# A change to a kernel

A Trainium2 kernel in raw Bass. Each change is traced through the code before it is run; then its result is given, and at the end why.

## The inputs

From the reference program:

~~~python
D_MODEL = 1024
BATCH = 1
SEQ = 1024
DEPTH = 2
DEC_BATCH = 8
DEC_SEQ = 8
PAST_LEN = 1024
PAGE_SIZE = 128
N_A = (DEPTH + 1) // 2
N_C = DEPTH // 2
HD = 64
H_A = (D_MODEL // 2) // HD
KVH = 2
HPG = H_A // KVH
L_CMP = 32
L_SEL = 64
N_SEL = 8
WINDOW = 512
ROPE_THETA = 10000.0
Q_BLOCK = 128
FORCE_BONUS = 1.0e4
NEG_INF = -1.0e30
TINY = 1.0e-30
C_B = D_MODEL // 2
CONV_W = 31
D_C = D_MODEL
POOL_WINDOWS = (2, 4, 8, 16)
N_POOL_GROUPS = 4
G_C = D_C // N_POOL_GROUPS
POOL_HIST = max(POOL_WINDOWS) - 1
D_FF = int(math.ceil(8 * D_MODEL / 3 / 256)) * 256
ALPHA = (2 * DEPTH) ** 0.25
BETA = (8 * DEPTH) ** -0.25
Q_COLS = H_A * HD
KV_COLS = KVH * HD
GATE_COLS = 3 * H_A
IN_A = Q_COLS + 6 * KV_COLS + GATE_COLS + 2 * C_B
OUT_A = Q_COLS + C_B
kernel_name = 'nsa_conformer_pool_deepnorm_step'
~~~

The reference program's inputs, by name, type and shape:

~~~text
x_prompt: float32 [1, 1024, 1024]
x_sample: float32 [8, 8, 1024]
cache_kv: float32 [1, 80, 128, 4, 2, 64]
state_win: float32 [1, 8, 512, 2, 2, 64]
state_conv: float32 [1, 8, 30, 512]
state_pool: float32 [1, 8, 15, 1024]
page_table: int32 [8, 8]
w_in_a: float32 [1, 1024, 2328]
w_cmp_k: float32 [1, 32, 64, 64]
pe_cmp_k: float32 [1, 32, 64]
w_cmp_v: float32 [1, 32, 64, 64]
pe_cmp_v: float32 [1, 32, 64]
conv_w: float32 [1, 31, 512]
conv_b: float32 [1, 512]
conv_ln_g: float32 [1, 512]
conv_ln_b: float32 [1, 512]
w_out_a: float32 [1, 1024, 1024]
w_in_c: float32 [1, 1024, 1024]
w_grp_c: float32 [1, 4, 256, 256]
scale_c: float32 [1, 1024]
w_out_c: float32 [1, 1024, 1024]
ln1_g: float32 [2, 1024]
ln1_b: float32 [2, 1024]
ln2_g: float32 [2, 1024]
ln2_b: float32 [2, 1024]
w1: float32 [2, 1024, 2816]
w3: float32 [2, 1024, 2816]
w2: float32 [2, 2816, 1024]
~~~

## The kernel

This version passes the check below. Parts that the changes do not touch are left out, as marked.

~~~python
from contextlib import ExitStack
import concourse.bass as bass
from concourse import mybir
F32 = mybir.dt.float32
F32R = mybir.dt.float32r
I32 = mybir.dt.int32
ACT = mybir.ActivationFunctionType
ALU = mybir.AluOpType
AX = mybir.AxisListType
P = 128
D = 1024
KT = D // P
NP_TOK = 1024
SB, SS = 8, 8
T = NP_TOK + SB * SS
CH = 364
NCH = 3
TP = CH * NCH
LAST = NP_TOK - 2 * CH
HD, G, R = 64, 2, 4
QT_N = NP_TOK // P
CW = 31
CT = 4
UEP = CW - 1 + NP_TOK
UES = CW - 1 + SS
UEW = UEP + SB * UES
FT = 22
FG = FT // 2
NB = 32
PAGES = 8
JOB = 32
BATCH = 8
NPOOL = 80
BIG = 1.0e30
TINY = 1.0e-30
EPS = 1e-5
SCALE = HD ** -0.5
ALPHA = 4 ** 0.25
# ... lines 39 to 44 stand in the diff
PUW = PUP + SB * PUS
IN_ORDER = ["ks", "kw", "gb0", "ga0", "kc", "vc", "vs", "gb1", "ga1", "vw", "gb2", "ga2",
            "q0", "q1", "gb3", "ga3", "q2", "q3", "gl"]
KV_AT = {"kc": 0, "vc": 1, "ks": 2, "vs": 3, "kw": 4, "vw": 5}
N_IN = len(IN_ORDER)
N_FFN = 3 * FT
# ... lines 51 to 62 left out
PR_CW, PR_CB, PR_CG, PR_CN = 0, CT * CW, CT * CW + 4, CT * CW + 8
PR_SC = PR_CN + 4
PR_LN = PR_SC + 8
PR_N = PR_LN + 64
# ... lines 67 to 76 left out
SC_N = SC_SIN + NB * (1 + SB) + 3
def build(nc, xT, wst, params, consts, att_c, smp_c, cosT, sinT, pe_t, cw_k, cw_v, hist_c, hist_p, invc,
# ... lines 79 to 81 left out
    def place(name, shape, dt, at):
        return nc.alloc_sbuf_tensor_at(name, shape, dt, offset=at)
    def size(*dims):
        n = 4
        for d in dims:
            n *= d
        return -(-n // 32) * 32
# ... lines 89 to 96 left out
    r_f = base[0]
# ... lines 98 to 103 left out
    RAW = place("RAW", [P, RING, 1024], F32, r_w)
    WH = place("WH", [P, RING, 1024], F32R, r_w + size(RING, 1024))
    WL = place("WL", [P, RING, 1024], F32R, r_w + 2 * size(RING, 1024))
    CST = place("CST", [P, 3, P], F32, r_c)
    PR = place("PR", [P, PR_N], F32, r_c + size(3 * P))
    ident, ones_d, ones_c = CST[:, 0, :], CST[:, 1, :], CST[:, 2, :]
# ... lines 110 to 118 stand in the diff
    ROT = place("ROT", [P, TP], F32, r_t + 2 * size(TP))
    SG = place("SG", [P, TP], F32, r_t + 3 * size(TP))
    GT = place("GT", [24, TP], F32, r_t + 3 * size(TP))
    PTAB = place("PTAB", [1, 64], I32, r_t + 4 * size(TP))
    GN = place("GN", [P, QT_N, 24], F32, r_t + 4 * size(TP) + 256)
    GNS = place("GNS", [P, 4, 3], F32, r_t + 4 * size(TP) + 256 + size(QT_N * 24))
    MS = place("MS", [P, R, SB * SS], F32, r_t + 4 * size(TP) + 256 + size(QT_N * 24) + 64)
    assert size(P) + r_t + 4 * size(TP) + 256 + size(QT_N * 24) + 64 + 1024 <= end
    def kv(name):
        i = KV_AT[name]
        return KV4[:, i, :] if i < 4 else KV2[:, i - 4, :]
    PG = place("PG", [P, 2, JOB, P], F32, r_x)
    CWK = place("CWK", [P, 32, P], F32, r_x + size(64, P))
    CWV = place("CWV", [P, 32, P], F32, r_x + size(96, P))
# ... lines 133 to 138 left out
    SMC = place("SMC", [P, SC_N], F32, r_x + 2 * g_bytes + size(24, P))
    assert 2 * g_bytes + size(24, P) + size(SC_N) <= 2 * size(KT, TP)
    VNAT = place("VNAT", [P, 2, QT_N, G, HD + 1], F32, r_y + size(R, TP))
    r_xh, r_xl = r_x + size(4, TP), r_x + size(KT, TP) + size(4, TP)
    QQ = [XH, XL]
    KK = [[place(f"KK{b}{g}", [P, NP_TOK], F32R, r_xh + (2 * b + g) * size(NP_TOK)) for g in range(G)] for b in range(2)]
    QLM = [place("QLM0", [P, R, TP], F32R, r_y), place("QLM1", [P, R, NP_TOK], F32R, r_w)]
    KE = [[place(f"KE{b}{g}", [P, NP_TOK], F32R, r_xl + (2 * b + g) * size(NP_TOK)) for g in range(G)] for b in range(2)]
    KCC = [place(f"KCC{g}", [P, NB], F32R, r_xl + 4 * size(NP_TOK) + g * size(NB)) for g in range(G)]
    assert 4 * size(NP_TOK) + 2 * size(NB) <= size(4, TP) and size(R, NP_TOK) <= size(RING + 1, 1024)
    a = [r_u]
# ... lines 150 to 158 left out
    PB = scratch("PB", [P, 2, 1056])
# ... lines 160 to 164 left out
    ST = scratch("ST", [P, 288])
    assert a[0] <= r_t + 3 * size(TP), (a[0], r_t)
    KR = place("KR", [P, 2, NB * (1 + SB)], F32, a[0] - size(288) - size(256) - size(512) - size(1024))
    f = [r_f]
# ... lines 169 to 180 left out
    UP = place("UP", [P, KT, PUW], F32, r_f)
    s_at = r_f + size(KT, PUW)
    SUM = place("SUM", [P, 2, PUW], F32, s_at)
# ... lines 184 to 186 left out
    SQC = place("SQC", [P, CT, CH], F32, pb_at)
    MX = place("MX", [P, R, MR], F32, pb_at + size(CT, CH))
    CAUSR, FARR, IDR = [place(name, [P, P], F32R, pb_at + size(CT, CH) + size(R * MR) + n * size(P))
                        for n, name in enumerate(("CAUSR", "FARR", "IDR"))]
    OT = place("OT", [P, 2, R * P], F32, pb_at)
    PT = place("PT", [P, 4, R * P], F32, pb_at + size(2, 1056))
    assert size(CT, CH) + size(R * MR) + 3 * size(P) <= size(2, 1056) and size(2, R * P) <= size(CT, CH)
    RSC = place("RSC", [P, NCH, CH], F32, r_t + 3 * size(TP))
    gsc = nc.dram_tensor("gate_bounce", (SB * SS, 24), F32, kind="Internal").ap()
    with ctx:
        PS = ctx.enter_context(nc.psum_tensor("PS", [P, 8, 512], F32))
        def sem(name):
            return ctx.enter_context(nc.semaphore(name))
# ... lines 200 to 209 left out
        set_free = {s: [sem(f"set_free_{s}_{q}") for q in range(2)] for s in ("f0", "f1")}
        hist_loaded = sem("hist_loaded")
        ue_zeroed = sem("ue_zeroed")
        rot_full, rot_free = sem("rot_full"), sem("rot_free")
        sg_full, sg_free, ga_full = sem("sg_full"), sem("sg_free"), sem("ga_full")
        kv_evac = sem("kv_evac")
        roped = sem("roped")
        gated = sem("gated")
        conv_step = sem("conv_step")
# ... lines 219 to 225 stand in the diff
        cmp_acc = sem("cmp_acc")
        att_c_loaded = sem("att_c_loaded")
        smp_c_loaded = sem("smp_c_loaded")
        kr_done = sem("kr_done")
        turned, turned_out = sem("turned"), sem("turned_out")
# ... lines 231 to 249 left out
        q_hi, q_lo, q_zero, q_twice, v_ones = sem("q_hi"), sem("q_lo"), sem("q_zero"), sem("q_twice"), sem("v_ones")
# ... lines 251 to 272 left out
        for n, (m, kind, kb) in enumerate(steps):
# ... lines 274 to 279 left out
        for m in range(N_PH):
# ... lines 281 to 288 left out
            for j, item in enumerate(todo):
# ... lines 290 to 292 left out
        unit_of = {item: u for u, item in enumerate(flow)}
        by_act = [item[0] in ("turn", "rows") for item in flow]
# ... lines 295 to 303 left out
        HIGHS = [(QT[HALF[g], :, 0:NP_TOK], QQ[g][HALF[g], 0:R, 0:NP_TOK]) for g in range(G)] + \
            [(kv(name)[HALF[g], 0:NP_TOK], KE[b][g][HALF[g], :]) for b, name in enumerate(("ks", "kw")) for g in range(G)] + \
            [(KCT[HALF[g], 0:NB], KCC[g][HALF[g], :]) for g in range(G)] + \
            [(ATC[:, AC_CAUS:AC_CAUS + P], CAUSR[:, :]), (ATC[:, AC_WM:AC_WM + P], FARR[:, :]), (ident, IDR[:, :])]
        TWICE = [(QQ[g][HALF[g], 0:R, 0:NP_TOK], QQ[g][HALF[1 - g], 0:R, 0:NP_TOK], g + 1) for g in range(G)] + \
            [(KE[b][g][HALF[g], :], KK[b][g][HALF[g], :], G + 2 * b + g + 1) for b in range(2) for g in range(G)]
        LOWS = [(QT[HALF[g], :, 0:NP_TOK], QQ[g][HALF[g], 0:R, 0:NP_TOK], QLM[g][HALF[g], :, 0:NP_TOK], G) for g in (1, 0)] + \
            [(kv(name)[HALF[g], 0:NP_TOK], KE[b][g][HALF[g], :], KK[b][g][HALF[1 - g], :], G + 2 * b + g + 1)
             for b, name in enumerate(("ks", "kw")) for g in range(G)] + \
# ... lines 313 to 315 left out
        def turns():
            for k, name in enumerate(("vs", "vw")):
                for h in range(2):
                    yield [(kv(name)[:, (4 * h + j) * P:(4 * h + j + 1) * P], P, P) for j in range(4)], \
                        VNAT[:, k, 4 * h:4 * h + 4, :, 0:HD], P
            for k, name in enumerate(("vs", "vw")):
                for h in range(2):
                    yield [(kv(name)[:, NP_TOK + (4 * h + j) * SS:NP_TOK + (4 * h + j + 1) * SS], P, SS)
                           for j in range(4)], VN[:, k, 4 * h:4 * h + 4, :], SS
            for h in range(2):
                yield [(KR[:, 1, NB * (1 + 4 * h + j):NB * (2 + 4 * h + j)], P, NB) for j in range(4)], \
                    VCS[:, 4 * h:4 * h + 4, :], NB
        TURNS = list(turns())
        T_GATE, T_VBD = len(TURNS), len(TURNS) + 1
        N_TURNS = len(TURNS) + 2
        def page_loads(eng, job, part):
            n, b = JOB // 2, job % 2
            for i0 in range(0, n, BATCH):
                at = JOB * b + n * part + i0
                pages = [eng.value_load(PTAB[0:1, at + i:at + i + 1], min_val=0, max_val=NPOOL - 1) for i in range(BATCH)]
# ... lines 336 to 343 stand in the diff
                    eng.dma_start(PG[:, b, n * part + i0 + i, :], cache[bass.ds(page, 1), :, job // 2, :]
                                  .rearrange("a p n -> (a p) n")).then_inc(pg_loaded[b], 16)
        def sample_windows(eng, gi):
            b2 = gi % 2
            eng.dma_start(KWS[b2][:, :, :], swk[2 * gi:2 * gi + 2].rearrange("b p n -> p b n")).then_inc(sp_loaded[b2], 16)
            eng.dma_start(VWS[b2][:, :, :, :], swv[2 * gi:2 * gi + 2].rearrange("b p k n -> p b k n")).then_inc(sp_loaded[b2], 16)
        @block.sync
        def _(sp):
            sp.dma_start(CST[:, :, :], consts).then_inc(c_loaded, 16)
            sp.dma_start(PR[:, :], params).then_inc(c_loaded, 16)
            for k in range(KT):
                sp.dma_start(XRAW[:, k, :], xT[k]).then_inc(x_loaded[k], 16)
            sp.dma_start(COS[:, :], cosT).then_inc(c_loaded, 16)
            sp.dma_start(SIN[:, :], sinT).then_inc(c_loaded, 16)
            for c in range(CT):
                sp.dma_start(UE[:, c, UEP:].rearrange("p (b u) -> p b u", b=SB)[:, :, 0:CW - 1],
                             hist_c[:, c]).then_inc(hist_loaded, 16)
            sp.dma_start(PTAB[:, :], ptab).then_inc(c_loaded, 16)
            def weights(start, n, from_round=0):
                with sp.Fori(from_round, n // RING) as it:
                    for s in range(RING):
                        sp.wait_ge(w_split, it * RING + start + s + 1)
                        sp.dma_start(RAW[:, s, :], wst[bass.ds(it * RING + start + s, 1), :, :]
                                     .rearrange("a p n -> (a p) n")).then_inc(raw_loaded[s], 16)
            weights(0, EARLY, 1)
            sp.wait_ge(c_loaded, 5 * 16)
            for job in range(4):
                page_loads(sp, job, 0)
                if job == 0:
                    sp.wait_ge(gl_done, 1)
                    sp.wait_ge(roped, 6)
                    for n in range(2):
                        sp.dma_start(kvT[2 + n], KV4[:, 2 + n, :]).then_inc(kv_stored, 16)
                        sp.dma_start(kvT[4 + n], KV2[:, n, :]).then_inc(kv_stored, 16)
                    sp.dma_start(gsc.rearrange("t n -> n t"), GT[0:24, NP_TOK:T], allow_slow_non_contiguous=True).then_inc(g_out, 16)
            sp.wait_ge(gated, CT)
            sp.dma_start(convT[:, :, 0, :], UE[:, :, NP_TOK:UEP]).then_inc(kv_stored, 16)
            for c in range(CT):
                sp.dma_start(convT[:, c, 1:, :], UE[:, c, UEP:].rearrange("p (b u) -> p b u", b=SB)
                             [:, :, SS:]).then_inc(kv_stored, 16)
            sp.wait_ge(g_out, 16)
            rows = gsc.rearrange("(gi bb s) (g r br) -> g r bb s gi br", g=G, r=R, bb=2, s=SS)
            for bb in range(2):
                for g in range(G):
# ... lines 388 to 394 stand in the diff
            def sample_pages(gi):
                b2 = gi % 2
                for i0 in range(0, 2 * PAGES, BATCH):
                    at = 2 * PAGES * gi + i0
                    pages = [sp.value_load(PTAB[0:1, at + i:at + i + 1], min_val=0, max_val=NPOOL - 1) for i in range(BATCH)]
                    for i, page in enumerate(pages):
                        sp.dma_start(KVP[b2][:, i0 + i, :, :].rearrange("p k n -> p (k n)"),
                                     cache[bass.ds(page, 1), :, 2:4, :].rearrange("a p k n -> (a p) (k n)")
                                     ).then_inc(sp_loaded[b2], 16)
            sp.wait_ge(job_done, 3)
            sample_pages(0)
            sp.wait_ge(job_done, 4)
            for gi in range(1, 4):
                if gi >= 2:
                    sp.wait_ge(s_pv, 3 * (gi - 1))
                sample_pages(gi)
                sample_windows(sp, gi)
            sp.dma_start(win_old, win_past).then_inc(stored, 16)
            sp.wait_ge(p_v, N_STEPS)
            for k in range(KT):
                sp.dma_start(Y[:, k, :], xT[k]).then_inc(x_again, 16)
            weights(EARLY, N_W - EARLY)
        @block.gpsimd
        def _(pool):
# ... lines 419 to 433 left out
            for src, dst, ready in TWICE:
                pool.wait_ge(q_hi, ready)
                pool.tensor_copy(dst, src.bitcast(F32)).then_inc(q_twice, 1)
# ... lines 437 to 440 left out
        def _(pe):
# ... lines 442 to 513 left out
            def conv_norm():
                for c in range(NCH):
                    mean(CA, ones_c, CT, 0, c)
                for c in range(NCH):
                    var(SQC, ones_c, CT, 0, c)
# ... lines 519 to 523 left out
                wide_mean(L, 0)
                wide_mean(L, 1)
                wide_var(L, 0)
            def norm_rest(L):
                wide_mean(L, 2)
                wide_var(L, 1)
# ... lines 530 to 563 stand in the diff
                mm = pe.transpose(PS[:, turn_bank(T_GATE), i * 24:(i + 1) * 24], GT[0:24, i * P:(i + 1) * P],
                                  ident[0:24, 0:24])
            mm.then_inc(turned, 1)
            pe.wait_ge(turned_out, T_VBD - 1)
            pe.transpose(PS[0:NB, turn_bank(T_VBD), 0:P], KR[:, 1, 0:NB], ident).then_inc(turned, 1)
            pe.wait_ge(turned_out, N_TURNS)
            pe.wait_ge(kct_done, 1)
            pe.wait_ge(smp_c_loaded, 16)
            turn = 0
            for gi in range(4):
                b2 = gi % 2
                def pairs():
                    for bb in range(2):
                        for g in range(G):
                            j = 2 * bb + g
                            at = NP_TOK + (2 * gi + bb) * SS
# ... lines 580 to 583 left out
                for bb, g, rows, feat, q, at in pairs():
                    mm = pe.matmul(PS[rows, 5, 0:NB], q, KCT[feat, NB * (1 + 2 * gi + bb):NB * (2 + 2 * gi + bb)],
# ... lines 586 to 588 left out
                for bb, g, rows, feat, q, at in pairs():
                    pe.matmul(PS[rows, 0, :], q, KWS[b2][feat, bb, :], start=True, stop=True)
                    mm = pe.matmul(PS[rows, 1, 0:SS], q, kv("kw")[feat, at:at + SS], start=True, stop=True)
                mm.then_inc(s_win, 1)
                for bb, g, rows, feat, q, at in pairs():
                    for h in range(2):
                        pe.matmul(PS[rows, 2 + h, :], q, KVP[b2][feat, 8 * bb + 4 * h:8 * bb + 4 * h + 4, 0, :],
                                  start=True, stop=True)
                    mm = pe.matmul(PS[rows, 4, 0:SS], q, kv("ks")[feat, at:at + SS], start=True, stop=True)
                mm.then_inc(s_sel, 1)
                pe.wait_ge(s_pc, gi + 1)
                pe.matmul(PS[:, 5, 64:64 + NB], SMC[:, SC_G:SC_G + P], ST[:, 64:64 + NB], start=True, stop=True).then_inc(s_imp, 1)
                def turned_tiles(src, cols):
# ... lines 602 to 604 left out
                    for n, (lo, hi) in enumerate(cols):
# ... lines 606 to 610 left out
                for bb, g, rows, feat, q, at in pairs():
                    mm = pe.matmul(PS[rows, 7, 0:HD], PTB[0:NB, 0, rows], VCS[:, 2 * gi + bb, feat], start=True, stop=True)
                mm.then_inc(s_pv, 1)
                pe.wait_ge(s_exp, 2 * gi + 1)
                turned_tiles(PB[:, 0, :], [(k * P, k * P + P) for k in range(4)])
# ... lines 616 to 679 left out
            def scores(n):
# ... lines 681 to 684 left out
                if n == first_step[m, WINDOW]:
                    pe.wait_ge(a_act, taken(("rows", m)))
# ... lines 687 to 707 left out
            pe.wait_ge(v_ones, 1)
# ... lines 709 to 722 left out
            pe.wait_ge(cv_lo, CT)
# ... lines 724 to 778 left out
        def _(act):
# ... lines 780 to 793 left out
            act.wait_ge(hist_loaded, 16 * CT)
            for n, name in enumerate(IN_ORDER):
                src = banks(n % 2)
                act.wait_ge(full["in"], n + 1)
                if name in ("ks", "kw") or name[0] == "q":
                    dst = QT[:, int(name[1]), :] if name[0] == "q" else kv(name)
                    act.activation(chunks(dst), src, ACT.Copy).then_inc(rot_full, 1)
# ... lines 801 to 814 left out
                elif name[:2] == "ga":
                    c = int(name[2])
                    act.activation(UE[:, c, CW - 1:CW - 1 + 2 * CH].rearrange("p (c t) -> p c t", c=2), src[:, 0:2, :], ACT.Copy).then_inc(ga_full, 1)
                    act.activation(UE[:, c, CW - 1 + 2 * CH:UEP], src[:, 2, 0:LAST], ACT.Copy).then_inc(ga_full, 1)
                    act.activation(UE[:, c, UEP:].rearrange("p (b u) -> p b u", b=SB)[:, :, CW - 1:],
                                   src[:, 2, LAST:LAST + SB * SS].rearrange("p (b s) -> p b s", b=SB), ACT.Copy).then_inc(ga_full, 1)
                    act.wait_ge(ga_full, 3 * (c + 1))
                elif name == "gl":
                    act.wait_ge(sg_free, CT)
                    act.activation(chunks(GT[0:24, :]), src[0:24], ACT.Sigmoid).then_inc(gl_done, 1)
                    act.wait_ge(gl_done, 1)
                else:
                    act.activation(chunks(kv(name)), src, ACT.Copy).then_inc(kv_evac, 1)
                    act.wait_ge(kv_evac, {"kc": 1, "vc": 2, "vs": 3, "vw": 4}[name])
# ... lines 829 to 851 stand in the diff
            act.wait_ge(vbd_zero, 1)
            for g in range(G):
                for r in range(R):
                    ins = act.activation(VBD[32 * r:32 * r + 32, g, r * HD:(r + 1) * HD],
                                         PS[0:NB, 4 + T_VBD % 2, g * HD:(g + 1) * HD], ACT.Copy)
# ... lines 857 to 860 left out
            for gi in range(4):
                act.wait_ge(s_cexp_in, gi + 1)
                act.activation(ST[:, 32:64], ST[:, 0:32], ACT.Exp, scale=SCALE).then_inc(s_cexp, 1)
                def move(dsts):
                    nonlocal turn
                    act.wait_ge(s_turn, turn + 1)
                    for dst, src in dsts:
                        ins = act.activation(dst, src, ACT.Copy)
                    ins.then_inc(s_turned, 1)
                    turn += 1
                for kind in range(2):
                    act.wait_ge(s_masked, 2 * gi + kind + 1)
                    n = (W_HIST, 8 * P)[kind] + SS
                    act.activation(PB[:, kind, 0:n], PB[:, kind, 0:n], ACT.Exp, bias=ST[:, 200 + kind:201 + kind], scale=SCALE,
# ... lines 875 to 890 left out
            def conv_norm():
# ... lines 892 to 895 left out
                for c in range(NCH):
# ... lines 897 to 899 left out
                    act.activation(SQC[:, :, :], CA[:, :, c * CH:(c + 1) * CH], ACT.Square).then_inc(ln_sq, 1)
# ... lines 901 to 905 left out
            def wide_norm(L, g_at, last=False):
                b = NCH * L
                bias = PR_LN + g_at + KT
# ... lines 909 to 915 left out
                def high(c):
                    for k in range(KT):
                        act.wait_ge(wn_scaled, KT * (b - NCH + c) + k + 1)
                        act.activation(XH[:, k, c * CH:(c + 1) * CH], Y[:, k, c * CH:(c + 1) * CH], ACT.Identity,
                                       bias=PR[:, bias + k:bias + k + 1]).then_inc(wn_hi, 1)
                def whole(c):
                    for k in range(KT):
                        act.wait_ge(wn_scaled if last else wn_lo, KT * ((b - NCH) + c) + k + 1)
                        y = Y[:, k, c * CH:(c + 1) * CH]
                        act.activation(y, y, ACT.Identity, bias=PR[:, bias + k:bias + k + 1]).then_inc(wn_y, 1)
# ... lines 926 to 947 left out
            act.activation(XH[:, 0:4, NP_TOK:T], MS[:, :, :], ACT.Copy).then_inc(ms_hi, 1)
# ... lines 949 to 971 left out
            def move_out(n):
                m, kind, _ = steps[n]
# ... lines 974 to 990 left out
            for c in range(CT):
                act.activation(CA[:, c, :], CA[:, c, :], ACT.Silu).then_inc(cv_act, 1)
            act.wait_ge(cv_act, CT)
            act.wait_ge(p_v, N_STEPS)
            for c in range(CT):
                act.activation(XH[:, 4 + c, :], CA[:, c, :], ACT.Copy).then_inc(cv_hi, 1)
# ... lines 997 to 1024 left out
            for e, m in enumerate(POOL_ORDER):
# ... lines 1026 to 1033 left out
                act.activation(POUT[:, m, 0, :], UP[:, m, NP_TOK:PUP], ACT.Copy).then_inc(up_in, 1)
# ... lines 1035 to 1037 left out
            for e, m in enumerate(POOL_ORDER):
                act.wait_ge(d_done, 2 * (e + 1))
                act.wait_ge(full["inc"], KT)
                act.activation(XH[:, m, 0:NP_TOK], UP[:, m, PH:PUP], ACT.Copy).then_inc(dh_done, 1)
                act.activation(XH[:, m, NP_TOK:T].rearrange("p (b s) -> p b s", b=SB),
                               UP[:, m, PUP:].rearrange("p (b u) -> p b u", b=SB)[:, :, PH:], ACT.Copy).then_inc(dh_done, 1)
            for e, m in enumerate(POOL_ORDER):
                act.wait_ge(full["grp"], 2 * (e // 2) + 2)
                act.activation(chunks(XH[:, m, :]), banks(e % 2), ACT.Identity, scale=PR[:, PR_SC + m:PR_SC + m + 1]).then_inc(zh_done, 1)
# ... lines 1047 to 1055 left out
        def _(dve):
            chain = [0]
            def link(ins):
                chain[0] += 1
                ins.then_inc(dv, 1)
                dve.wait_ge(dv, chain[0])
# ... lines 1062 to 1067 left out
            dve.memset(UE[:, :, 0:CW - 1], 0.0).then_inc(ue_zeroed, 1)
# ... lines 1069 to 1073 left out
            def rope(dst):
                rots[0] += 1
                dve.wait_ge(rot_full, 5 * rots[0])
                dve.tensor_tensor(dst, dst, COS[:, :], ALU.mult).then_inc(dv, 1)
                dve.tensor_tensor(ROT[:, :], ROT[:, :], SIN[:, :], ALU.mult).then_inc(dv, 1)
                chain[0] += 2
                dve.wait_ge(dv, chain[0])
                dve.tensor_tensor(dst, dst, ROT[:, :], ALU.add).then_inc(roped, 1)
                dve.wait_ge(roped, rots[0])
                dve.sem_inc(rot_free, 1)
            def gate(c):
                dve.wait_ge(sg_full, c + 1)
                dve.wait_ge(ga_full, 3 * (c + 1))
                dve.tensor_tensor(UE[:, c, CW - 1:UEP], UE[:, c, CW - 1:UEP], SG[:, 0:NP_TOK], ALU.mult).then_inc(dv, 1)
                s = UE[:, c, UEP:].rearrange("p (b u) -> p b u", b=SB)[:, :, CW - 1:]
                dve.tensor_tensor(s, s, SG[:, NP_TOK:T].rearrange("p (b s) -> p b s", b=SB), ALU.mult).then_inc(dv, 1)
                chain[0] += 2
                dve.wait_ge(dv, chain[0])
                dve.sem_inc(sg_free, 1)
                dve.sem_inc(gated, 1)
# ... lines 1094 to 1110 stand in the diff
            gate(0)
            conv(0, range(CW))
# ... lines 1113 to 1149 stand in the diff
            dve.wait_ge(kct_done, 1)
            dve.wait_ge(turned_out, N_TURNS)
            dve.wait_ge(g_in, 16 * 16)
            for gi in range(4):
                dve.wait_ge(s_cmp, gi + 1)
                if gi:
# ... lines 1156 to 1160 left out
                link(dve.tensor_reduce(ST[:, 191:192], ST[:, 32:64], AX.X, ALU.add))
                link(dve.reciprocal(ST[:, 191:192], ST[:, 191:192]))
                dve.tensor_scalar(ST[:, 64:96], ST[:, 32:64], ST[:, 191:192], None, ALU.mult).then_inc(s_pc, 1)
# ... lines 1164 to 1166 left out
                def masked(kind, parts):
                    for n, (dst, src, mask) in enumerate(parts):
                        link(dve.tensor_tensor_reduce(dst, src, mask, 1.0, -3.0e38, ALU.add, ALU.max, ST[:, 192 + n:193 + n]))
                    link(dve.tensor_tensor(ST[:, 194:195], ST[:, 192:193], ST[:, 193:194], ALU.max))
                    dve.tensor_scalar(ST[:, 200 + kind:201 + kind], ST[:, 194:195], -SCALE, None, ALU.mult).then_inc(s_masked, 1)
                    dve.wait_ge(s_masked, 2 * gi + kind + 1)
                masked(0, [(PB[:, 0, 0:W_HIST], PS[:, 0, :], SMC[:, SC_WM:SC_WM + W_HIST]),
                           (PB[:, 0, W_HIST:W_HIST + SS], PS[:, 1, 0:SS], SMC[:, SC_WM + W_HIST:SC_WM + W_HIST + SS])])
                dve.wait_ge(s_imp, gi + 1)
                link(dve.memset(ST[:, 128:145], 0.0))
                link(dve.tensor_reduce(ST[:, 128:144], PS[:, 5, 64:64 + NB].rearrange("p (b t) -> p b t", t=2), AX.X, ALU.add))
                link(dve.tensor_tensor(ST[:, 128:145], ST[:, 128:145], SMC[:, SC_SB:SC_SB + 17], ALU.add))
                link(dve.max(ST[:, 150:158], ST[:, 128:145]))
                link(dve.match_replace(ST[:, 160:177], ST[:, 150:158], ST[:, 128:145], TAKEN))
                link(dve.tensor_scalar(ST[:, 160:176], ST[:, 160:176], TAKEN, -1.0, ALU.is_equal, ALU.add))
                link(dve.tensor_scalar(ST[:, 160:176], ST[:, 160:176], BIG, None, ALU.mult))
                dve.wait_ge(s_sel, gi + 1)
                masked(1, [(PB[:, 1, 0:8 * P].rearrange("p (b t) -> p b t", t=64),
                            PS[:, 2:4, :].rearrange("p a (b t) -> p (a b) t", t=64),
                            ST[:, 160:176, None].to_broadcast([P, 16, 64])),
                           (PB[:, 1, 8 * P:8 * P + SS], PS[:, 4, 0:SS], SMC[:, SC_NEW:SC_NEW + SS])])
                dve.wait_ge(s_exp, 2 * gi + 2)
                link(dve.reciprocal(ST[:, 204:206], ST[:, 204:206]))
                link(dve.tensor_tensor(ST[:, 204:206], ST[:, 204:206], GNS[:, gi, 2:0:-1], ALU.mult))
                dve.wait_ge(s_pv, 3 * gi + 3)
                o = OC[:, 0, 0, :]
                link(dve.tensor_scalar(o, PS[:, 7, 0:HD], GNS[:, gi, 0:1], None, ALU.mult))
                link(dve.scalar_tensor_tensor(out=o, in0=PS[:, 7, HD:2 * HD], scalar=ST[:, 204:205], in1=o, op0=ALU.mult, op1=ALU.add))
                dve.scalar_tensor_tensor(out=o, in0=PS[:, 7, 2 * HD:3 * HD], scalar=ST[:, 205:206], in1=o, op0=ALU.mult, op1=ALU.add).then_inc(s_mixed, 1)
# ... lines 1196 to 1206 left out
            def conv_norm():
                for c in range(NCH):
                    centre(CA[:, :, c * CH:(c + 1) * CH], CT, 0, c)
                for b in range(2):
                    for g in range(G):
                        dve.tensor_tensor(KE[b][g][HALF[1 - g], :].rearrange("p (k t) -> p k t", t=64),
# ... lines 1213 to 1215 left out
                                          ALU.add if b == SELECTED else ALU.max).then_inc(q_lo, 1)
# ... lines 1217 to 1220 left out
                for c in range(NCH):
                    dve.wait_ge(ln_var, c + 1)
                    dve.tensor_scalar(RSC[:, c, :], PS[:, 3 + c, 0:CH], EPS, None, ALU.add).then_inc(ln_ve, 1)
                dve.wait_ge(ln_cent, NCH)
            def conv_scale(step):
# ... lines 1226 to 1232 left out
                else:
                    for k in range(CT):
                        dve.tensor_scalar(x[:, k, :], x[:, k, :], PR[:, PR_CG + k:PR_CG + k + 1], PR[:, PR_CN + k:PR_CN + k + 1],
                                          ALU.mult, ALU.add).then_inc(dv, 1)
# ... lines 1237 to 1241 left out
            def wide_norm(L, g_at, started=False, last=False):
                b = NCH * L
                gain, bias = PR_LN + g_at, PR_LN + g_at + KT
                def plus_eps(c):
                    dve.wait_ge(ln_var, b + c + 1)
                    dve.tensor_scalar(RS[:, c % 2, :], PS[:, 3 + c, 0:CH], EPS, None, ALU.add).then_inc(ln_ve, 1)
                def scale(c):
# ... lines 1249 to 1251 left out
                    for k in range(KT):
                        y = Y[:, k, c * CH:(c + 1) * CH]
                        dve.scalar_tensor_tensor(out=y, in0=y, scalar=PR[:, gain + k:gain + k + 1], in1=RS[:, c % 2, :],
                                                 op0=ALU.mult, op1=ALU.mult).then_inc(wn_scaled, 1)
                def low(c):
                    dve.wait_ge(wn_scaled, KT * (b - NCH + c + 1))
                    for k in range(KT):
                        at = slice(c * CH, (c + 1) * CH)
                        dve.wait_ge(wn_hi, KT * (b - NCH + c) + k + 1)
                        dve.scalar_tensor_tensor(out=XL[:, k, at], in0=Y[:, k, at], scalar=PR[:, bias + k:bias + k + 1],
                                                 in1=XHf[:, k, at], op0=ALU.add, op1=ALU.subtract).then_inc(wn_lo, 1)
# ... lines 1263 to 1286 left out
            def cmp_scores(m):
# ... lines 1288 to 1290 left out
                dve.tensor_tensor(sc, PS[:, b, 0:P].rearrange("p (r n) -> p r n", r=R),
                                  cma[:, None, :].to_broadcast([P, R, NB]), ALU.add).then_inc(a_dve, 1)
# ... lines 1293 to 1295 left out
            def cmp_probs(m):
# ... lines 1297 to 1303 left out
                dve.tensor_tensor(sc, sc, ST[:, 128:132, None].to_broadcast([P, R, NB]), ALU.mult).then_inc(p_cpc, 1)
# ... lines 1305 to 1331 left out
            def cmp_values(m):
                b = room(("cmpv", m))
                dve.tensor_tensor(OC[:, :, m % G, :], PS[:, b, 0:R * HD].rearrange("p (r d) -> p r d", r=R),
                                  gates(m, 0)[:, :, None].to_broadcast([P, R, HD]), ALU.mult).then_inc(a_dve, 1)
                dve.wait_ge(a_dve, taken(("cmpv", m)))
            def mix(m, kind):
# ... lines 1338 to 1343 left out
                dve.tensor_tensor(t, acc[:, :, HALF[g]], ST[:, 240:244, None].to_broadcast([P, R, HD]), ALU.mult).then_inc(a_dve, 1)
# ... lines 1345 to 1348 left out
                else:
                    dve.tensor_tensor(o, o, t, ALU.add).then_inc(p_mixed, 1)
# ... lines 1351 to 1381 left out
            for c in range(CT):
                dve.wait_ge(cv_hi, c + 1)
                dve.tensor_tensor(XL[:, 4 + c, :], CA[:, c, :], XHf[:, 4 + c, :], ALU.subtract).then_inc(cv_lo, 1)
            out_low(QT_N - 1)
            def residual(st, ln):
                for m in range(KT):
                    dve.wait_ge(full[st], m + 1)
                    y = chunks(Y[:, m, :])
                    dve.scalar_tensor_tensor(out=y, in0=y, scalar=ALPHA, in1=banks(m % 2), op0=ALU.mult, op1=ALU.add).then_inc(dv, 1)
# ... lines 1391 to 1395 left out
            def ffn(st):
                def hidden(it, q):
                    dve.wait_ge(full[st], it * 4 + (2 * q + 2))
                    dve.wait_ge(silu_done[q], it + (1 + pairs_done[0]))
                    dve.tensor_tensor(chunks(HT[:, q, :]), chunks(SL[:, :]), banks(1), ALU.mult).then_inc(ht_done[q], 1)
# ... lines 1401 to 1455 left out
            for e, m in enumerate(POOL_ORDER):
# ... lines 1457 to 1459 left out
                for s in range(group + 1):
                    dst = SUM[:, s % 2, :]
# ... lines 1462 to 1465 left out
                for lo, hi in ((PH, PUP), (PUP + PH, PUW)):
                    dve.scalar_tensor_tensor(out=UP[:, m, lo:hi], in0=src[:, lo:hi], scalar=1.0 / w, in1=UP[:, m, lo:hi],
                                             op0=ALU.mult, op1=ALU.subtract).then_inc(d_done, 1)
                dve.wait_ge(d_done, 2 * e + 2)
            for e, m in enumerate(POOL_ORDER):
                dve.wait_ge(dh_done, 2 * e + 2)
                link(dve.tensor_tensor(XL[:, m, 0:NP_TOK], UP[:, m, PH:PUP], XHf[:, m, 0:NP_TOK], ALU.subtract))
                dve.tensor_tensor(XL[:, m, NP_TOK:T].rearrange("p (b s) -> p b s", b=SB),
                                  UP[:, m, PUP:].rearrange("p (b u) -> p b u", b=SB)[:, :, PH:],
                                  XHf[:, m, NP_TOK:T].rearrange("p (b s) -> p b s", b=SB), ALU.subtract).then_inc(dl_done, 1)
            for e, m in enumerate(POOL_ORDER):
                dve.wait_ge(zh_done, e + 1)
                dve.scalar_tensor_tensor(out=chunks(XL[:, m, :]), in0=banks(e % 2), scalar=PR[:, PR_SC + m:PR_SC + m + 1],
                                         in1=chunks(XHf[:, m, :]), op0=ALU.mult, op1=ALU.subtract).then_inc(zl_done, 1)
# ... lines 1480 to 1528 left out
def layouts(i):
# ... lines 1530 to 1560 left out
    rows = np.concatenate([cols[f"q{r}"] for r in range(R)] + [np.arange(512, 1024)])
# ... lines 1562 to 1591 left out
def results(o):
    import numpy as np
    y = o["yT"].transpose(2, 1, 0).reshape(TP, D)
    kvT, conv, pool = o["kvT"], o["convT"], o["poolT"]
    kv = kvT[:4].transpose(2, 0, 1).reshape(TP, 4, G, HD)
# ... lines 1597 to 1599 left out
    conv = conv.transpose(2, 3, 1, 0).reshape(9, CW - 1, CT * P)
# ... lines 1601 to 1617 left out
~~~

## The check

Each version is built for the chip and then run in the instruction-level simulator with its race detector on. The run must end, and the outputs must be finite and agree with the reference within bounds. A version can fail by a data race, a semaphore race, a deadlock, NaN or inf, wrong values, a read of memory that it has not written, or a refusal by the build. The simulator fills memory that was never written with NaN and refuses most reads of bytes that still belong to an earlier tile.

## Change 1, to the kernel above

~~~diff
--- before.py
+++ after.py
@@ -39,6 +39,7 @@
 TAKEN = -3.0e38
 W_HIST = 512
 MR = 18
+CWP = 8
 PH = 15
 PUP = PH + NP_TOK
 PUS = PH + SS
@@ -110,9 +111,10 @@
     QT = place("QT", [P, R, TP], F32, r_y)
     KV4 = place("KV4", [P, 4, TP], F32, r_y + size(R, TP))
     KV2 = place("KV2", [P, 2, TP], F32, r_f)
-    CA = place("CA", [P, CT, TP], F32, r_f + size(2, TP))
+    CAU = place("CAU", [P, CT * (TP + UEW)], F32, r_f + size(2, TP))
+    CA = CAU[:, 0:CT * TP].rearrange("p (c t) -> p c t", c=CT)
+    UE = CAU[:, CT * TP:].rearrange("p (c t) -> p c t", c=CT)
     r_u = r_f + size(2, TP) + size(CT, TP)
-    UE = place("UE", [P, CT, UEW], F32, r_u)
     r_t = r_u + size(CT, UEW)
     COS = place("COS", [P, TP], F32, r_t)
     SIN = place("SIN", [P, TP], F32, r_t + size(TP))
@@ -219,7 +221,7 @@
         dv = sem("dv")
         gl_done = sem("gl_done")
         kv_stored, kc_stored = sem("kv_stored"), sem("kc_stored")
-        cw_loaded = [sem("cw_loaded_k"), sem("cw_loaded_v")]
+        cw_loaded = [[sem(f"cw_loaded_{kind}{p}") for p in range(NB // CWP)] for kind in "kv"]
         pg_loaded = [sem("pg_loaded0"), sem("pg_loaded1")]
         pe_loaded, vbd_in = sem("pe_loaded"), sem("vbd_in")
         job_done = sem("job_done")
@@ -336,8 +338,9 @@
                 if i0 == 0 and job == 0:
                     eng.wait_ge(full["in"], N_IN)
                     if part == 0:
-                        eng.dma_start(CWK[:, :, :], cw_k).then_inc(cw_loaded[0], 16)
-                        eng.dma_start(CWV[:, :, :], cw_v).then_inc(cw_loaded[1], 16)
+                        for kind, (t, src) in enumerate(((CWK, cw_k), (CWV, cw_v))):
+                            for p in range(0, NB, CWP):
+                                eng.dma_start(t[:, p:p + CWP, :], src[:, p:p + CWP, :]).then_inc(cw_loaded[kind][p // CWP], 16)
                 elif i0 == 0 and job >= 2:
                     eng.wait_ge(job_done, job - 1)
                 for i, page in enumerate(pages):
@@ -388,7 +391,7 @@
                     for r in range(R):
                         at = 32 * (2 * bb + g) + r * SS
                         sp.dma_start(GNS[at:at + SS, :, :], rows[g, r, bb]).then_inc(g_in, 16)
-            sp.wait_ge(conv_step, 2 * CW * CT)
+            sp.wait_ge(conv_step, (CW + 3) * CT)
             sp.wait_ge(roped, 6)
             sp.wait_ge(kv_stored, 9 * 16)
             sp.dma_start(ATC[:, :], att_c).then_inc(att_c_loaded, 16)
@@ -530,34 +533,40 @@
                 wide_var(L, 2)
             project("in", AT_IN, N_IN)
             pe.wait_ge(c_loaded, 5 * 16)
-            def compress(out, w, src):
+            def compress(out, w, src, arriving=None):
                 for p in range(NB):
+                    if arriving and p % CWP == 0:
+                        pe.wait_ge(arriving[p // CWP], 16)
                     mm = pe.matmul(out, w[:, p, :], src(p), start=(p == 0), stop=(p == NB - 1))
                 return mm
             pe.wait_ge(free["in"], 2 + N_IN)
             pe.wait_ge(pe_loaded, 16 * 2)
             for kind, w in enumerate((CWK, CWV)):
-                pe.wait_ge(cw_loaded[kind], 16)
                 compress(PS[:, kind, 288:288 + NB + 1], w,
-                         lambda p: KV4[:, kind, 0:NP_TOK + NB].rearrange("q (n p) -> q n p", p=NB)[:, :, p])
-            for job in range(4):
-                kind, half = job // 2, job % 2
-                w = (CWK, CWV)[kind]
-                pe.wait_ge(cw_loaded[kind], 16)
-                pe.wait_ge(pg_loaded[half], JOB * 16 * (kind + 1))
-                mm = compress(PS[:, kind, NB + half * P:NB + (half + 1) * P], w,
-                              lambda p: PG[:, half, :, :].rearrange("q a (n p) -> q (a n) p", p=NB)[:, :, p])
-                mm.then_inc(job_done, 1)
+                         lambda p: KV4[:, kind, 0:NP_TOK + NB].rearrange("q (n p) -> q n p", p=NB)[:, :, p], cw_loaded[kind])
             def turn_bank(n):
                 return 4 + n % 2
-            pe.wait_ge(kr_done, 1)
-            pe.wait_ge(roped, 6)
-            for n, (srcs, _, rows) in enumerate(TURNS):
+            def turn_in(n):
+                srcs, _, rows = TURNS[n]
                 if n >= 2:
                     pe.wait_ge(turned_out, n - 1)
                 for j, (src, _, _) in enumerate(srcs):
                     mm = pe.transpose(PS[0:rows, turn_bank(n), j * P:(j + 1) * P], src, ident)
                 mm.then_inc(turned, 1)
+            for job in range(4):
+                kind, half = job // 2, job % 2
+                w = (CWK, CWV)[kind]
+                pe.wait_ge(pg_loaded[half], JOB * 16 * (kind + 1))
+                mm = compress(PS[:, kind, NB + half * P:NB + (half + 1) * P], w,
+                              lambda p: PG[:, half, :, :].rearrange("q a (n p) -> q (a n) p", p=NB)[:, :, p])
+                mm.then_inc(job_done, 1)
+                if job == 2:
+                    for n in range(4):
+                        turn_in(n)
+            pe.wait_ge(kr_done, 1)
+            pe.wait_ge(roped, 6)
+            for n in range(4, len(TURNS)):
+                turn_in(n)
             pe.wait_ge(turned_out, T_GATE - 1)
             pe.wait_ge(gl_done, 1)
             for i in range(QT_N):
@@ -829,23 +838,25 @@
                     if name in ("kc", "vc"):
                         act.dma_start(kvT[KV_AT[name]], kv(name)).then_inc(kc_stored, 16)
                 act.sem_inc(free["in"], 1)
+                if name == "gb2":
+                    act.wait_ge(kc_stored, 16 * 2)
+                    for kind in range(2):
+                        act.dma_start(KV4[:, kind, NP_TOK:NP_TOK + NB], pe_t[:, kind]).then_inc(pe_loaded, 16)
             act.wait_ge(c_loaded, 5 * 16)
-            act.wait_ge(kc_stored, 16 * 2)
-            for kind in range(2):
-                act.dma_start(KV4[:, kind, NP_TOK:NP_TOK + NB], pe_t[:, kind]).then_inc(pe_loaded, 16)
             for job in range(4):
                 page_loads(act, job, 1)
-            act.wait_ge(job_done, 4)
-            act.dma_start(SMC[:, :], smp_c).then_inc(smp_c_loaded, 16)
-            sample_windows(act, 0)
             for n, (srcs, dst, rows) in enumerate(TURNS):
                 act.wait_ge(turned, n + 1)
-                if n == 0:
+                if n == 4:
                     act.wait_ge(kv_stored, 9 * 16)
                     act.wait_ge(job_done, 4)
                 src = PS[0:rows, 4 + n % 2, 0:4 * P]
                 src = src.rearrange("p (j g d) -> p j g d", j=4, g=G) if n < 4 else src.rearrange("p (j t) -> p j t", j=4)
                 act.activation(dst, src, ACT.Copy).then_inc(turned_out, 1)
+                if n == 3:
+                    act.wait_ge(job_done, 4)
+                    act.dma_start(SMC[:, :], smp_c).then_inc(smp_c_loaded, 16)
+                    sample_windows(act, 0)
             act.wait_ge(turned, T_GATE + 1)
             act.activation(GN[:, :, :].rearrange("p i n -> p (i n)"), PS[:, 4 + T_GATE % 2, 0:QT_N * 24], ACT.Copy).then_inc(turned_out, 1)
             act.wait_ge(turned, T_VBD + 1)
@@ -1094,17 +1105,21 @@
             def conv(c, taps):
                 for j in taps:
                     w = PR[:, PR_CW + c * CW + j:PR_CW + c * CW + j + 1]
-                    parts = [(CA[:, c, 0:NP_TOK], UE[:, c, j:j + NP_TOK]),
-                             (CA[:, c, NP_TOK:T].rearrange("p (b s) -> p b s", b=SB),
-                              UE[:, c, UEP:].rearrange("p (b u) -> p b u", b=SB)[:, :, j:j + SS])]
-                    for q, (dst, src) in enumerate(parts):
-                        if j == 0:
-                            dve.tensor_scalar(dst, src, w, PR[:, PR_CB + c:PR_CB + c + 1], ALU.mult, ALU.add).then_inc(conv_step, 1)
-                        else:
-                            dve.wait_ge(conv_step, 2 * (c * CW + j) + q - 1)
-                            dve.scalar_tensor_tensor(out=dst, in0=src, scalar=w, in1=dst, op0=ALU.mult, op1=ALU.add).then_inc(conv_step, 1)
-            dve.memset(CA[:, :, T:TP], 0.0).then_inc(ue_zeroed, 1)
-            dve.wait_ge(ue_zeroed, 2)
+                    dst, src = CAU[:, c * TP:c * TP + UEW - CW + 1], UE[:, c, j:j + UEW - CW + 1]
+                    if j == 0:
+                        dve.tensor_scalar(dst, src, w, PR[:, PR_CB + c:PR_CB + c + 1], ALU.mult, ALU.add).then_inc(conv_step, 1)
+                    else:
+                        dve.scalar_tensor_tensor(out=dst, in0=src, scalar=w, in1=dst, op0=ALU.mult, op1=ALU.add).then_inc(conv_step, 1)
+                    dve.wait_ge(conv_step, c * (CW + 3) + j + 1)
+                    if j == CW - 1:
+                        out = CA[:, c, NP_TOK:T].rearrange("p (b s) -> p b s", b=SB)
+                        got = CAU[:, c * TP + UEP:c * TP + UEW].rearrange("p (b u) -> p b u", b=SB)[:, :, 0:SS]
+                        dve.tensor_copy(out[:, 0:1, :], got[:, 0:1, :]).then_inc(conv_step, 1)
+                        dve.wait_ge(conv_step, c * (CW + 3) + CW + 1)
+                        dve.tensor_copy(out[:, 1:SB, :], got[:, 1:SB, :]).then_inc(conv_step, 1)
+                        dve.wait_ge(conv_step, c * (CW + 3) + CW + 2)
+                        dve.memset(CA[:, c, T:TP], 0.0).then_inc(conv_step, 1)
+            dve.wait_ge(ue_zeroed, 1)
             dve.wait_ge(hist_loaded, 16 * CT)
             rope(kv("ks"))
             rope(kv("kw"))
@@ -1113,37 +1128,38 @@
             gate(1)
             conv(1, range(CW))
             gate(2)
-            conv(2, range(0, 12))
+            conv(2, range(0, 3))
             rope(QT[:, 0, :])
-            conv(2, range(12, 20))
+            conv(2, range(3, 9))
             rope(QT[:, 1, :])
-            conv(2, range(20, CW))
+            conv(2, range(9, CW))
             gate(3)
+            conv(3, range(0, 6))
             rope(QT[:, 2, :])
-            conv(3, range(0, 8))
+            conv(3, range(6, 14))
             rope(QT[:, 3, :])
-            conv(3, range(8, CW))
-            dve.wait_ge(conv_step, 2 * CW * CT)
-            dve.wait_ge(job_done, 4)
+            conv(3, range(14, CW))
+            dve.wait_ge(conv_step, (CW + 3) * CT)
             dve.wait_ge(kv_stored, 9 * 16)
-            dve.wait_ge(smp_c_loaded, 16)
             dve.wait_ge(att_c_loaded, 16)
             dve.memset(VBD[:, :, :], 0.0).then_inc(vbd_zero, 1)
-            dve.memset(VNAT[:, :, :, :, HD:HD + 1], 1.0).then_inc(v_ones, 1)
             link(dve.tensor_copy(QS[:, :, :, :].rearrange("p b r s -> p r b s"),
                                  QT[:, :, NP_TOK:T].rearrange("p r (b s) -> p r b s", b=SB)))
             nkc = NB * (1 + SB)
+            rotc = PB[:, 0, 0:nkc]
             for kind in range(2):
-                link(dve.tensor_copy(ST[:, 250 + kind:251 + kind], PS[:, kind, nkc + NB:nkc + NB + 1]))
-            for kind in range(2):
+                dve.wait_ge(job_done, 2 * kind + 2)
                 bias = ST[:, 250 + kind:251 + kind]
+                link(dve.tensor_copy(bias, PS[:, kind, nkc + NB:nkc + NB + 1]))
                 link(dve.tensor_scalar(KR[:, kind, 0:NB], PS[:, kind, nkc:nkc + NB], bias, None, ALU.add))
                 link(dve.tensor_scalar(KR[:, kind, NB:nkc], PS[:, kind, NB:nkc], bias, None, ALU.add))
+                if kind == 0:
+                    for q in range(4):
+                        o = q ^ 1
+                        link(dve.tensor_copy(PB[32 * q:32 * q + 32, 0, 0:nkc], KR[32 * o:32 * o + 32, 0, :]))
             dve.sem_inc(kr_done, 1)
-            rotc = PB[:, 0, 0:nkc]
-            for q in range(4):
-                o = q ^ 1
-                link(dve.tensor_copy(PB[32 * q:32 * q + 32, 0, 0:nkc], KR[32 * o:32 * o + 32, 0, :]))
+            dve.memset(VNAT[:, :, :, :, HD:HD + 1], 1.0).then_inc(v_ones, 1)
+            dve.wait_ge(smp_c_loaded, 16)
             link(dve.tensor_tensor(KCT[:, :], KR[:, 0, :], SMC[:, SC_COS:SC_COS + nkc], ALU.mult))
             link(dve.tensor_tensor(rotc, rotc, SMC[:, SC_SIN:SC_SIN + nkc], ALU.mult))
             dve.tensor_tensor(KCT[:, :], KCT[:, :], rotc, ALU.add).then_inc(kct_done, 1)
~~~

### Trace

1. The hunks, in order.
- `CWP = 8` is added.
- `CA` and `UE` become two views of one tensor `CAU`, at the same bytes.
- `cw_loaded` becomes 2 × 4 semaphores, and `CWK`/`CWV` load in four DMAs each.
- The SP wait before the `ATC` load becomes `conv_step >= (CW + 3) * CT`.
- PE: `compress` waits per weight piece. Turns 0 to 3 move behind job 2, ahead of the `kr_done` and `roped` waits. They use banks 4 and 5.
- ACT: the `pe_t` DMA moves into the loop at `gb2`. The `kv_stored` and `job_done` waits move from n == 0 to n == 4. The `SMC` and window loads move behind n == 3.
- DVE: `conv` becomes one wide instruction per tap, plus two copies and a memset per channel.
- DVE: the taps are interleaved differently. `job_done` is awaited per kind. The `VNAT` memset and the `smp_c_loaded` wait move later.

2. Layout. TP = 1092, UEP = 1054, UES = 38, UEW = 1358. `size(CT, TP)` = 17472 bytes, a multiple of 32, so `UE` still starts at `r_u`. The four-engine operand kinds are unchanged: SBUF fp32 on DVE.

3. Wide conv footprint. The width is 1358 − 31 + 1 = 1328.
- c = 0 writes `CAU` [0, 1328), which spills 236 columns into `CA[1]`.
- c = 3 writes [3276, 4604), which spills past 4368 into `UE[0]` columns 0 to 235.
- Source at j = 30 is `UE[c]` [30, 1358), in bounds. It is fully written by the memset (0:30), ACT (30:1054), and history plus ACT for the sample part.
- The sample output for batch b sits at column 1054 + 38b + s, which `got` addresses. `got` is only read up to 1054 + 266 + 7 = 1327, inside the written width.

4. Copy overlap.
- The first copy reads 1054:1062 and writes 1024:1032.
- The second reads from 1092 up and writes 1032:1088, so source and destination are disjoint. It overwrites 1054:1062 only after `wait_ge(conv_step, c*34 + 32)`.
- The memset of 1088:1092 follows the wait for c*34 + 33.

5. `conv_step` count. Each channel gives 31 + 3 = 34, total 136, matching both `(CW + 3) * CT` waits. Tap 0 of channel c+1 overwrites the spill that the second copy read, and that copy was awaited. The memset is not awaited before that tap, but its columns end at (c+1)·TP, where the tap's range starts. Its increment and the tap's come from the same FIFO queue, and the wait c*34 + 1 needs both.

6. Does the c = 3 spill hit a reader of `UE[0]`? Conv 0 finished long before. The `convT` stores read `UE[:, :, NP_TOK:UEP]` and columns from 1054 up, never 0 to 235. ACT's write and `gate(0)` precede it through `ga_full` and `dv`. The spill is harmless.

7. Weight pieces. Each of the 8 semaphores has one DMA and one wait for 16 at p = 0, 8, 16, 24 in the first compress loop. The job loop comes later on PE and inherits those waits.

8. `pe_t` DMA at `gb2`. The `kc` and `vc` stores are issued earlier in `IN_ORDER` (positions 4 and 5, against 10), so `kc_stored >= 32` is reachable and orders the overwrite of `KV4[:, 0:2, 1024:1056]`. PE still waits `pe_loaded >= 32`.

9. PE turns 0 to 3 read `kv("vs")` and `kv("vw")`. `pe.wait_ge(free["in"], 2 + N_IN)` follows every ACT evacuation, so the sources are written and the banks free. Liveness: ACT's `page_loads` for job 3 needs `job_done >= 2` only. ACT then evacuates turns 0 to 3, which lets PE pass `turned_out >= 1, 2` and run job 3. There is no cycle.

10. Where does `VNAT` lie? It is at `r_y + size(R, TP)`, the address of `KV4`. Per partition it is 2·8·2·65 = 2080 floats, with the k = 0 half at 0 to 1039 and k = 1 at 1040 to 2079.
- `KV4[:, 0]` (kc) is floats 0 to 1091.
- `KV4[:, 1]` (vc) is floats 1092 to 2183.
- `KV4[:, 2:4]` starts at 2184, outside `VNAT`.

So `VNAT` overwrites only kc and vc. Their readers are the `kc_stored` stores, awaited by ACT at `gb2`, and the first compress loop. That loop precedes the transposes on PE. The Trainium skill, "PSUM — Partial Sum Buffer", states that matmuls start and complete in program order, so `turned >= 1` implies those reads are done. ACT's wait also inherits the `pe_t` landing through PE's `pe_loaded` wait. The stores counted in `kv_stored` read `KV4[:, 2:4]`, `KV2` and `UE`, none inside `VNAT`, so dropping that wait for n < 4 is safe. Turns 4 onward write `VN` and `VCS`, whose placement is left out; both waits still stand before them.

11. DVE `job_done` per kind. Kind 0 reads `PS[:, 0]` after `job_done >= 2`. Jobs 0 and 1 and the earlier compress wrote bank 0, while jobs 2 and 3 write bank 1 and the turns write banks 4 and 5. These are different banks. Kind 1 waits for 4. All later PE use of banks 0 and 1 follows `kr_done` and `kct_done`.

12. Early writes to `VBD`, `QS`, `ST`, `KR` and `PB`, now before `job_done >= 4`. `PB` and `ST` come from `scratch` starting at `r_u`, and `KR` lies in the same area: `UE`, `COS`, `SIN`, `ROT`. They are guarded by `conv_step >= 136`, the ropes and `kv_stored >= 144`, all kept. The assert keeps them below `r_t + 3 * size(TP)`, and their start at `r_u` keeps them away from `PG`/`CWK`/`CWV` at `r_x`. The placements of `VBD` and `QS` are left out.

13. `SMC` at `r_x + 2*g_bytes + ...` overlaps the job buffers, and its load still waits `job_done >= 4`, as do the `sample_windows(act, 0)` loads. DVE reads `SMC` only after the moved `smp_c_loaded` wait. ACT reaches that load after n = 3, needing only PE job 3. PE turn 4 needs `kr_done`, raised before DVE's `smp_c_loaded` wait. `kv_stored` needs `gated >= 4` and SP's job 3 loads, which need `job_done >= 2`. Nothing waits in a circle.

14. `VNAT` ones memset. It touches column 64 only, disjoint from ACT's `0:HD` writes. It follows `job_done >= 4`, which covers PE's reads of kc and vc. The `kc_stored` order arrives through ACT's `pe_t` issue, `pe_loaded` and PE.

15. `ue_zeroed` has one increment left and is awaited at 1.

16. Weighing. No printed line shows a fault. The riskiest new access is ACT's early write of `VNAT` over kc and vc without `kv_stored`; it is closed by `act.wait_ge(turned, n + 1)` together with `act.wait_ge(kc_stored, 16 * 2)`. The residual risk lies in the unprinted placements of `VBD` and `QS`. The forecast is a pass.

Verdict before the run: it passes the check (chance of passing: 77 in 100).

### Result

The version passed the check. It also gave the right result on a Trainium2 chip.

## Why change 1 passed

A near version read memory that it had not written, or went out of bounds:

~~~text
RuntimeError: Attempt to read data for sbuf tensor CA_61 (id: 18) accessed memory that's potentially conflicting with
  - CAF_62 (line 84, 
~~~

From that version to this one:

~~~diff
--- before.py
+++ after.py
@@ -112,8 +112,8 @@
     KV4 = place("KV4", [P, 4, TP], F32, r_y + size(R, TP))
     KV2 = place("KV2", [P, 2, TP], F32, r_f)
-    CA = place("CA", [P, CT, TP], F32, r_f + size(2, TP))
+    CAU = place("CAU", [P, CT * (TP + UEW)], F32, r_f + size(2, TP))
+    CA = CAU[:, 0:CT * TP].rearrange("p (c t) -> p c t", c=CT)
+    UE = CAU[:, CT * TP:].rearrange("p (c t) -> p c t", c=CT)
     r_u = r_f + size(2, TP) + size(CT, TP)
-    CAF = place("CAF", [P, 3 * TP + UEW], F32, r_f + size(2, TP))
-    UE = place("UE", [P, CT, UEW], F32, r_u)
     r_t = r_u + size(CT, UEW)
     COS = place("COS", [P, TP], F32, r_t)
@@ -1106,5 +1106,5 @@
                 for j in taps:
                     w = PR[:, PR_CW + c * CW + j:PR_CW + c * CW + j + 1]
-                    dst, src = CAF[:, c * TP:c * TP + UEW - CW + 1], UE[:, c, j:j + UEW - CW + 1]
+                    dst, src = CAU[:, c * TP:c * TP + UEW - CW + 1], UE[:, c, j:j + UEW - CW + 1]
                     if j == 0:
                         dve.tensor_scalar(dst, src, w, PR[:, PR_CB + c:PR_CB + c + 1], ALU.mult, ALU.add).then_inc(conv_step, 1)
@@ -1114,5 +1114,5 @@
                     if j == CW - 1:
                         out = CA[:, c, NP_TOK:T].rearrange("p (b s) -> p b s", b=SB)
-                        got = CAF[:, c * TP + UEP:c * TP + UEW].rearrange("p (b u) -> p b u", b=SB)[:, :, 0:SS]
+                        got = CAU[:, c * TP + UEP:c * TP + UEW].rearrange("p (b u) -> p b u", b=SB)[:, :, 0:SS]
                         dve.tensor_copy(out[:, 0:1, :], got[:, 0:1, :]).then_inc(conv_step, 1)
                         dve.wait_ge(conv_step, c * (CW + 3) + CW + 1)
~~~

The weak point is the wide tap. It writes 1358 − 31 + 1 = 1328 columns from `c * TP`, although a channel holds only 1092. It therefore needs a flat view that runs across channels and, for c = 3, 236 floats into `UE[:, 0]` (3276 + 1328 − 4368).

The near version got that view from a second tensor: `CAF = place("CAF", [P, 3 * TP + UEW], ...)`, 4634 floats at the address of `CA`. The taps wrote columns `0:NP_TOK` of each channel under the name `CAF`. Only the copies and the memset wrote under `CA`, in columns 1024 to 1091. Later readers use `CA`, and the message refuses a read of `CA_61` that conflicts with `CAF_62`. The part printed names no instruction; the read is likely the first one in `conv_norm`.

The rule comes from the check and the message: most reads under one tensor of bytes last written under another are refused. The addresses are the same in both versions, so the near version would likely be harmless on a chip (not run).

`CAU = place("CAU", [P, CT * (TP + UEW)], ...)` keeps it right: `CA`, `UE` and the tap's `dst` are views of one tensor. Before the change, the taps wrote through `CA` itself.

The trace in hindsight. In step 5 the wait of the tap of channel c+1 is for `(c+1)*34 + 1`, not `c*34 + 1`. Steps 3 to 6 carried the forecast: width 1328, the spill of 236 columns, the count of 136, and no reader of `UE[0]` that the c = 3 spill hits. Step 2 checked `CAU` by address only and did not ask under which name the taps write what `CA` readers read, the point on which the near version failed. Step 16 ranked the `VNAT` write as the riskiest access instead.

Step 9 rested on the left-out start value of `free["in"]`, step 12 on `scratch` and `r_x`, and step 13 on `g_bytes`. The pass with the race detector on settles, for that run, the open placements of `VN`, `VCS`, `VBD` and `QS`.

To carry over. When a change needs a flat or wider view over bytes that other code reads under an existing name, check that writer and reader use views of one placed tensor. A second tensor placed at the same address made the simulator refuse the later read here.
